# A change to a kernel

A Trainium2 kernel in raw Bass. Each change is traced through the code before it is run; then its result is given, and at the end why.

## The inputs

From the reference program:

~~~python
D_MODEL = 1024
BATCH = 1
SEQ = 512
DEPTH = 1
EPS = 1e-6
HG_HEADS = 8
HG_DK = 128
HG_DV = D_MODEL // HG_HEADS
HG_KW = HG_HEADS * HG_DK
HG_VW = HG_HEADS * HG_DV
HG_CHUNK = 32
CONV_WIDTH = D_MODEL
CONV_K = 31
IN_SIZES = (HG_KW, HG_KW, HG_VW, HG_VW, CONV_WIDTH, CONV_WIDTH, D_MODEL, D_MODEL)
IN_SPLITS = tuple(int(s) for s in np.cumsum(IN_SIZES)[:-1])
N_IN = sum(IN_SIZES)
PEER_HEADS = 8
PEER_NKEYS = 128
PEER_EXPERTS = PEER_NKEYS * PEER_NKEYS
PEER_DQ = 256
PEER_TOPK = 16
PEER_BLOCK = 128
DEPTH_2 = 2
N_MIXERS = 3
HEAD_DIM = 64
BLOCK = 128
D_FF = 4 * D_MODEL
A_HEADS = D_MODEL // HEAD_DIM
A_GROUPS = ((128, 1, 6), (512, 4, 5), (2048, 16, 5))
B_HEADS = D_MODEL // (2 * HEAD_DIM)
C_HEADS = D_MODEL // HEAD_DIM
C_KV_HEADS = 4
C_GROUP = C_HEADS // C_KV_HEADS
GRID_W = 64
ROPE_THETA = 10000.0
AXIS_ROPE_DIM = HEAD_DIM // 2
NUM_BUCKETS = 32
REL_MAX_DISTANCE = 1024
REL_BIAS_HEADS = A_HEADS
_drawn_inputs = setup_inputs
def setup_inputs(seed=0):
    out = dict(first_inputs(seed))
    for name, value in second_inputs(seed + 1).items():
        if name != "x":
            out[name + "_2"] = value
    return out
def setup_inputs(seed=0):
    import zlib
    import numpy as np
    out = dict(_drawn_inputs(seed))
    spreads = {}
    factors = {'ada_b': 2.876,
     'norm1_g': 6.731,
     'hg_norm_g': 8.0,
     'conv_b': 7.927,
     'conv_ln_g': 8.0,
     'conv_ln_b': 8.0,
     'norm2_g': 6.133,
     'norm_mix_g_2': 4.848,
     'norm_final_g_2': 8.237,
     'b_lambda_2': 4.903,
     'b_subln_g_2': 46.441,
     'norm_mlp_g_2': 3.424}
    for name, (base, spread) in spreads.items():
        noise = np.random.default_rng([zlib.crc32(name.encode()), seed]).standard_normal(out[name].shape)
        drawn = base * np.exp(spread * noise) if base else spread * noise
        out[name] = jnp.asarray(drawn.astype(out[name].dtype))
    for name, factor in factors.items():
        out[name] = (out[name] * factor).astype(out[name].dtype)
    return out
~~~

## The kernel

This version passes the check below. Parts that the changes do not touch are left out, as marked.

~~~python
from contextlib import ExitStack, contextmanager
import numpy as np
import concourse.bass as bass
from concourse import mybir
from concourse.alu_op_type import AluOpType as ALU
P = 128
T = 512
D = 1024
KT = D // P
TT = T // P
EPS = 1e-6
HEADS = 8
CONV_K = 31
LEVELS = (64, 32, 16, 8, 4, 2, 1)
# ... lines 15 to 17 left out
A_GROUPS = ((128, 1, 6), (512, 4, 5), (2048, 16, 5))
# ... lines 19 to 23 left out
LOWEST = -3.0e38
STRIP = T + (TT - 1) * P
RING = 4
BANKS = 4
# ... lines 28 to 40 left out
RS_HEAD, RS_LN, RS_B = 1, 9, 15
# ... lines 42 to 44 left out
        self.eng, self.sem, self.count, self.regs = eng, sem, 0, []
    def value(self):
        v = self.count
        for reg, per in self.regs:
# ... lines 49 to 55 left out
    def done(self, ins):
        self.mark(ins)
        self.wait()
    def wait_but_last(self):
        v = self.count - 1
        for reg, per in self.regs:
# ... lines 62 to 72 left out
def build(nc, panels, xT, cols, consts, lmask, keysT, oh, rel, blam, ada_rest, outT, gdram, adram, btab, strips_dram):
# ... lines 74 to 77 left out
    v_, s_, g_, t_ = nc.vector, nc.scalar, nc.gpsimd, nc.tensor
    ctx = ExitStack()
    with ctx:
# ... lines 81 to 87 left out
        def sem(name):
            return ctx.enter_context(nc.semaphore(name))
        ps = ctx.enter_context(nc.psum_tensor("ps", [P, 8, 512], F32))
        hT = sb("hT", [P, KT, T])
        BF16 = mybir.dt.bfloat16
        uT, uT_r = both("uT", [P, KT, T])
        ring, ring_r = both("ring", [P, RING, KT, P])
        high_w = sb("high_w", [P, RING, KT, P], F32R)
        sq, sq_r = both("sq", [P, KT, T])
        st = sb("st", [P, 4, T])
        ms, sr, rt, rstd = (st[:, n, :] for n in range(4))
# ... lines 99 to 105 left out
        with nc.sbuf_tensor("arena", [P, 27520], F32) as arena:
# ... lines 107 to 111 left out
        ident, iota = cst[:, 0:P], cst[:, P:2 * P]
        def view(at, *shape):
            n = int(np.prod(shape))
            a = arena[:, at:at + n]
            if len(shape) == 1:
                return a
            names = "abcd"[:len(shape)]
            return a.rearrange("p (" + " ".join(names) + ") -> p " + " ".join(names),
                               **{names[k]: shape[k] for k in range(1, len(shape))})
# ... lines 121 to 176 left out
        qT, kT = (view(4096 * n, KT, T) for n in range(2))
        qT_r = parts[0]
        vtok = view(8192, TT, D)
        pb = view(12288, 2, 2, TT, T)
        strip = view(20480, 2, STRIP)
        pt = view(22272, 2, TT, T)
        qs = sq[:, 3:5, :]
        ks = sq[:, 5:7, :]
        vf = view(22272, 2, T)
        vs = view(26368, 2, TT, P)
        zs = slot[:, :, 0:A_HEADS * TT].rearrange("p a (b c) -> p a b c", c=TT)
        wg = sb("wg", [P, 3, TT])
        gm = sb("gm", [P, 4, TT])
        nm = sb("nm", [P, 2, TT])
        rz = sb("rz", [P, 2, TT])
        mx = sb("mx", [P, 2, TT])
        zt = sb("zt", [P, 2, TT])
# ... lines 194 to 200 stand in the diff
        bank_free = [sem(f"bank_free{i}") for i in range(BANKS)]
        x_in, c_in, in_ready = sem("x_in"), sem("c_in"), sem("in_ready")
        dve_step, ones_set = sem("dve_step"), sem("ones_set")
        sq_ready, u_ready = sem("sq_ready"), sem("u_ready")
        stat_done, rs_ms, rs_sqrt = sem("stat_done"), sem("rs_ms"), sem("rs_sqrt")
# ... lines 206 to 227 left out
        vt_done, vt_sb = sem("vt_done"), sem("vt_sb")
        g_in = [sem(f"g_in{i}") for i in range(2)]
        hid_ready = [sem(f"hid_ready{i}") for i in range(3)]
        strip_in = [[sem(f"strip_in{s}{i}") for i in range(2)] for s in range(2)]
        att = []
# ... lines 233 to 240 stand in the diff
        def col(name, k=0):
            return cc[:, COLS[name] + k:COLS[name] + k + 1]
        @block.sync
        def _(sp):
            for j in range(RING):
                sp.dma_start(ring[:, j], panels[j]).then_inc(w_slot[j], 16)
            with sp.Fori(0, 8 * Q_END // RING - 1) as i:
# ... lines 248 to 251 left out
            sp.dma_start(outT, sq[:]).then_inc(out_done, 16)
            sp.wait_ge(out_done, 16)
        @block.tensor
        def _(pe):
            not_split = [8 * Q_HEADS]
            def start_panel(q8, j, split, unit=8):
                if unit == 4:
# ... lines 259 to 267 left out
            def panel(q8, j, x, n=T, unit=8, ready=None):
                split = isinstance(x, tuple)
                start_panel(q8, j, split, unit)
                out = ps[:, j % BANKS, 0:n]
                for k in range(KT):
                    if ready:
                        pe.wait_ge(ready[0], ready[1] + k + 1)
                    if split:
                        wh, wl = (w[:, j % RING, k, :] for w in (high_w, ring_r))
                        xh, xl = (part[:, k, :] for part in x)
                        t_.matmul(out, wh, xh, start=(k == 0), stop=False)
                        t_.matmul(out, wh, xl, start=False, stop=False)
                        last = t_.matmul(out, wl, xh, start=False, stop=(k == KT - 1))
                    else:
                        last = t_.matmul(out, ring[:, j % RING, k, :], x[:, k, 0:n], start=(k == 0), stop=(k == KT - 1))
                last.then_inc(gemm_done, 1)
            def panel_tok(q8, j, x):
                start_panel(q8, j, True)
                for tt in range(TT):
                    out = ps[:, j % BANKS, tt * P:(tt + 1) * P]
                    for k in range(KT):
# ... lines 289 to 292 left out
                        last = t_.matmul(out, xh, wl, start=False, stop=(k == KT - 1))
                last.then_inc(gemm_done, 1)
            def stat(idx, tiles, ready, at):
                if idx:
                    pe.wait_ge(rs_ms, idx)
                for k, tile in enumerate(tiles):
                    pe.wait_ge(ready, at + k + 1)
                    last = t_.matmul(ps[:, 4, :], ones[:], tile, start=(k == 0), stop=(k == len(tiles) - 1))
                last.then_inc(stat_done, 1)
            def normed(r):
                return u_ready, KT * r
            def square_sum(r, k):
                if k == 0 and r:
                    pe.wait_ge(rs_ms, RS_NORM[r])
                pe.wait_ge(sq_ready, KT * r + k + 1)
                ins = t_.matmul(ps[:, 4, :], ones[:], sq[:, k, :], start=(k == 0), stop=(k == KT - 1))
                if k == KT - 1:
                    ins.then_inc(stat_done, 1)
# ... lines 311 to 317 left out
            for tab in range(2):
                for half in range(2):
                    last = t_.matmul(ps[0:16, 4 + 2 * tab + half, :], rbs[:], ohs[:, tab, half * 512:half * 512 + 512],
                                     start=True, stop=True)
            last.then_inc(tab_done, 1)
# ... lines 323 to 326 left out
            def ada_columns(bank, sums):
                for o in range(8):
                    last = t_.matmul(ps[:, bank, o:o + 1], sums(o), ones[:, 0:1], start=True, stop=True)
                last.then_inc(ada_done, 1)
# ... lines 331 to 428 left out
            for k in range(KT):
                pe.wait_ge(cv_ready, k + 1)
                last = t_.matmul(ps[:, 6, :], ones[:], cv[:, k, :], start=(k == 0), stop=(k == KT - 1))
            last.then_inc(mean_done, 1)
# ... lines 433 to 447 left out
            for hp in range(16):
                if hp >= 4:
                    pe.wait_ge(sc_sb, hp - 3)
                for tt in range(TT):
                    last = t_.matmul(ps[:, hp % 4, tt * P:(tt + 1) * P], qpeer[:, hp, tt * P:(tt + 1) * P], ky[:, hp, :],
                                     start=True, stop=True)
                last.then_inc(sc_done, 1)
            pe.wait_ge(sc_sb, 16)
            for tt in range(TT):
# ... lines 457 to 460 left out
                for n in range(3):
                    last = t_.transpose(ps[:, 4, n * P:(n + 1) * P], slot[:, n, :], ident)
                last.then_inc(slot_tr, 1)
                with pe.Fori(0, 4) as c:
                    for j in range(4):
                        for par in range(2):
# ... lines 467 to 469 left out
                            for k in range(4):
                                last = t_.matmul(ps[:, 6 + par, k * P:(k + 1) * P], brng[:, 4 * par + k, :],
                                                 arng[:, 4 * par + k, :], start=True, stop=True)
                            last.then_inc(gmm_done, 1)
# ... lines 474 to 500 left out
            with pe.Fori(0, GROUPS // 2 - 1) as i:
# ... lines 502 to 505 left out
            def attention(s, r, q_qkv, q_wo):
                a = att[s]
                norm(r)
                for j in range(16):
                    panel(q_qkv + j // 8, j % 8, (uT_r, sq_r), ready=None if j else normed(r))
                def token_major(j):
# ... lines 512 to 514 left out
                    for tt in range(TT):
                        last = t_.transpose(ps[:, 4 + j % 2, tt * P:(tt + 1) * P], vf[:, j % 2, tt * P:(tt + 1) * P], ident)
                    last.then_inc(vt_done, 1)
                for j in range(8):
                    panel(q_qkv + 2, j, (uT_r, sq_r))
                    if j:
                        token_major(j - 1)
                token_major(7)
# ... lines 523 to 576 stand in the diff
                    logits(0, 0, 0)
                    logits(0, 0, 1)
# ... lines 579 to 599 stand in the diff
            hidden(1, Q_MLP_A, 4)
            attention(1, 5, Q_QKV_B, Q_WO_B)
            norm(6)
            hidden(2, Q_MLP_B, 4)
            norm(7)
        LAST = {1: Q_WOUT, 2: Q_PEER + 31, 4: Q_WO_A, 5: Q_MLP_A + 7, 6: Q_WO_B, 7: Q_MLP_B + 7}
        @block.scalar
        def _(act):
            for dst, src in ((cc[:], cols), (cst[:], consts), (ohs, oh), (rbs[:], rel), (lm, lmask),
                             (lam, blam)):
                act.dma_start(dst, src).then_inc(c_in, 16)
# ... lines 611 to 613 left out
            def high(q8, j):
                if isinstance(q8, int) and 8 * q8 + j >= 8 * Q_END:
                    return
                act.wait_ge(w_slot[j % RING], q8 * 32 + 16 * (j // RING + 1))
                s_.activation(high_w[:, j % RING], ring[:, j % RING], ACT.Copy).then_inc(hi_ready, 1)
            def root(idx, n):
                s_.activation(small[:, 94:95], ones[:, 0:1], ACT.Abs_reciprocal_sqrt).then_inc(warm, 1)
                act.wait_ge(warm, n + 1)
                act.wait_ge(rs_ms, idx + 1)
                s_.activation(rt[:], ms[:], ACT.Abs_reciprocal_sqrt).then_inc(rs_sqrt, 1)
            def square(r, k):
                if k == 0:
                    if r:
                        act.wait_ge(stat_done, RS_NORM[r])
# ... lines 628 to 633 left out
                s_.activation(sq[:, k, :], hT[:, k, :], ACT.Square).then_inc(sq_ready, 1)
# ... lines 635 to 646 left out
            def high_x(r):
                n = KT * SPLIT_NORM[r]
                if r < 2:
                    for k in range(KT):
                        act.wait_ge(upre, n + k + 1)
                        s_.activation(sq[:, k, :], sq[:, k, :], ACT.Identity,
                                      bias=ada[:, 24 * r + k:24 * r + k + 1]).then_inc(shifted, 1)
                for k in range(KT):
# ... lines 655 to 658 left out
                    s_.activation(uT_r[:, k, :], sq[:, k, :], ACT.Copy).then_inc(x_high, 1)
# ... lines 660 to 663 left out
            for n in range(4):
                s_.activation(gtab[:, n // 2, (n % 2) * 512:(n % 2) * 512 + 512], ps[0:16, 4 + n, :], ACT.Copy).then_inc(tab_sb, 1)
# ... lines 666 to 668 left out
            s_.activation(lbt[:, 0:16], lbt[:, 0:16], ACT.Exp).then_inc(lb_sem, 1)
# ... lines 670 to 677 left out
            def head_out(t):
                act.wait_ge(v_free, t * 1 + 3)
                act.wait_ge(og_ready, t * 1 + 2)
                s_.activation(ob[:], ps[:, 6, :], ACT.Copy).then_inc(o_copied, 1)
                act.wait_ge(o_copied, t * 1 + 2)
                s_.activation(osq[:], ob[:], ACT.Square).then_inc(osq_ready, 1)
            def head_root(t):
                act.wait_ge(rs_ms, t * 1 + (RS_HEAD + 1))
                s_.activation(rt[:], ms[:], ACT.Abs_reciprocal_sqrt).then_inc(rs_sqrt, 1)
# ... lines 687 to 835 left out
            def gates(g, par):
                for k in range(8):
                    act.dma_start(gi[:, par, k, :].rearrange("p (a t) -> p a t", a=TT),
                                  gdram[:, bass.ds(g * 8 + k, 1)].rearrange("a i j t -> j (i a) t")).then_inc(g_in[par], 16)
# ... lines 840 to 897 left out
            def attention(s, r, q_qkv):
                a = att[s]
                norm(r)
                def token_major(j):
                    act.wait_ge(vt_done, 8 * s + j + 1)
                    s_.activation(vtok[:, :, j * P:(j + 1) * P], ps[:, 4 + j % 2, :].rearrange("p (a b) -> p a b", a=TT),
                                  ACT.Copy).then_inc(vt_sb, 1)
                for j in range(24):
                    taken(q_qkv, j)
                    if j < 8:
                        ins = s_.activation(qT[:, j, :], ps[:, j % BANKS, :], ACT.Copy, scale=0.125)
                    elif j < 16:
                        ins = s_.activation(kT[:, j - 8, :], ps[:, j % BANKS, :], ACT.Copy)
                    else:
                        if j >= 18:
                            act.wait_ge(vt_done, 8 * s + j - 17)
                        ins = s_.activation(vf[:, j % 2, :], ps[:, j % BANKS, :], ACT.Copy)
                    ins.then_inc(bank_free[j % BANKS], 1)
                    high(q_qkv, j + 3)
                    if j > 16:
                        token_major(j - 17)
                token_major(7)
                if s == 0:
                    act.wait_ge(strips_out, 64)
# ... lines 922 to 957 stand in the diff
                    act.wait_ge(bank_free[b], 2 * (q_qkv + 3))
                act.wait_ge(vt_sb, 8 * s + 8)
                stage(0, 0)
# ... lines 961 to 1007 stand in the diff
            hidden(1, Q_MLP_A, 4)
            act.wait_ge(lb_sem, 3)
            s_.activation(lamc[:, 0:2], lamc[:, 0:2], ACT.Exp).then_inc(lb_sem, 1)
            attention(1, 5, Q_QKV_B)
# ... lines 1012 to 1016 left out
        def _(ve):
# ... lines 1018 to 1022 left out
            def carry_waits():
                ve.sem_inc(carried, 1)
            def newton(idx):
                ve.wait_ge(rs_sqrt, idx * 1 + 1)
                S.done(v_.scalar_tensor_tensor(out=rstd[:], in0=rt[:], scalar=-0.5, in1=rt[:], op0=ALU.mult, op1=ALU.mult))
                S.done(v_.tensor_tensor(rstd[:], rstd[:], ms[:], ALU.mult))
                S.done(v_.scalar_tensor_tensor(out=rstd[:], in0=rstd[:], scalar=1.5, in1=rt[:], op0=ALU.add, op1=ALU.mult))
            def rsqrt(idx, width, bank=4):
                ve.wait_ge(stat_done, idx * 1 + 1)
                v_.tensor_scalar(ms[:], ps[:, bank, :], 1.0 / width, EPS, ALU.mult, ALU.add).then_inc(rs_ms, 1)
                newton(idx)
            def split_to(high, low, src):
                S.done(v_.tensor_scalar(high, src, 1.0, None, ALU.mult))
                return v_.tensor_tensor(low, src, high, ALU.subtract)
            def norm(r, gain):
# ... lines 1038 to 1042 left out
                if r in SPLIT_NORM:
                    for k in range(KT):
                        ve.wait_ge(x_high, KT * SPLIT_NORM[r] + k + 1)
                        v_.tensor_tensor((sq_r if r else ulo)[:, k, :], sq[:, k, :], uT_r[:, k, :], ALU.subtract).then_inc(u_ready, 1)
# ... lines 1047 to 1054 left out
            v_.tensor_tensor(lbt[:, 8:16], l1, lbt[:, 16:24], ALU.subtract).then_inc(lb_sem, 1)
# ... lines 1056 to 1071 left out
            def ada_out(nth, bank):
                ve.wait_ge(ada_done, nth * 1 + 1)
                to = ada[:, 8 * nth:8 * nth + 8] if isinstance(nth, int) else ada[:, bass.ds(nth * 8, 8)]
                v_.tensor_tensor(to, ps[:, bank, 0:8], ada_bias(nth * 8), ALU.add).then_inc(ada_evac, 1)
            ve.wait_ge(silu_c, 1)
            for n in range(16):
                s, k = n // 8, n % 8
                ve.wait_ge(w_slot[n % RING], 16 * (n // RING + 1))
                rows = ring[:, n % RING].rearrange("p a b -> p (a b)")
                if k == 0:
                    ins = v_.tensor_scalar(ada_front[:, s, :], rows, small[:, 0:1], None, ALU.mult)
                else:
                    ve.wait_ge(gemm_done, n)
                    ins = v_.scalar_tensor_tensor(out=ada_front[:, s, :], in0=rows, scalar=small[:, k:k + 1], in1=ada_front[:, s, :],
                                                  op0=ALU.mult, op1=ALU.add)
                ins.then_inc(gemm_done, 1)
# ... lines 1088 to 1248 left out
            def residual(q8, j, gain=None):
# ... lines 1250 to 1253 left out
                else:
                    ins = v_.tensor_tensor(hT[:, j, :], ps[:, j % BANKS, :], hT[:, j, :], ALU.add)
# ... lines 1256 to 1266 left out
            for tt in range(TT):
                for hp in range(16):
                    if tt == 0:
                        ve.wait_ge(sc_sb, hp + 1)
                    ins = best(qpeer[:, hp, tt * P:(tt + 1) * P], srep[:], sc16[:, hp, :], ix16u[:, hp, :])
# ... lines 1272 to 1286 left out
                for s in range(2):
# ... lines 1288 to 1292 left out
                    v_.tensor_reduce(slot[:, s, :], o3, AX.X, ALU.add).then_inc(slot_ready, 1)
                    ve.wait_ge(slot_ready, tt * 3 + (s + 1))
                g3 = slot[:, 2, :].rearrange("p (h k) -> p h k", k=TOPK)
                v_.tensor_tensor(g3, tops[:], tops[:, :, 0:1].broadcast_to([P, PEER_HEADS, TOPK]), ALU.subtract).then_inc(gate_in, 1)
# ... lines 1297 to 1303 left out
                with ve.Fori(0, 16) as i:
                    for par in range(2):
                        ve.wait_ge(gmm_done, i * 2 + (tt * 32 + par + 1))
                        for k in range(4):
                            t = i * 8 + (4 * par + k)
                            ins = v_.tensor_scalar(arng[:, 4 * par + k, :], iota[:], slotT[:, 0, bass.ds(t, 1)],
                                                   slotT[:, 2, bass.ds(t, 1)], ALU.is_equal, ALU.mult)
                            ins = v_.tensor_scalar(brng[:, 4 * par + k, :], iota[:], slotT[:, 1, bass.ds(t, 1)], None, ALU.is_equal)
                        ins.then_inc(hot_ready, 1)
            def tile(s, g, j, par, stored=False):
# ... lines 1314 to 1322 left out
                split_to(hid[par][0][:, j, :], hid[par][1][:, j, :], gel[:, j % 4, :]).then_inc(hid_ready[s], 1)
# ... lines 1324 to 1349 left out
            with S.loop(GROUPS // 2 - 1, 32) as i:
                stored_down(i * 2 + (q + 1), i * 2 + 1, 1)
                stored_down(i * 2 + (q + 2), i * 2 + 2, 0)
            down(0, q + GROUPS - 1)
            norm(2, lambda k: col("final", k))
# ... lines 1355 to 1378 stand in the diff
                    S.mark(v_.tensor_copy(zs[:, 1, sl, :], zt[:, hh, :].unsqueeze(1)))
                def combine_b(n, par):
                    for qt in range(TT):
                        ve.wait_ge(a["p_ready"], n * 8 + (4 + qt + 1))
                        S.mark(v_.reciprocal(rz[:, 0, qt:qt + 1], zt[:, 0, qt:qt + 1]))
                        S.done(v_.reciprocal(rz[:, 1, qt:qt + 1], zt[:, 1, qt:qt + 1]))
                        S.mark(v_.tensor_scalar(pb[:, par, 0, qt, :], pb[:, par, 0, qt, :], rz[:, 0, qt:qt + 1], None, ALU.mult))
                        S.done(v_.tensor_scalar(rz[:, 1, qt:qt + 1], rz[:, 1, qt:qt + 1], lamc[:, 3:4], None, ALU.mult))
                        v_.scalar_tensor_tensor(out=pb[:, par, 0, qt, :], in0=pb[:, par, 1, qt, :], scalar=rz[:, 1, qt:qt + 1],
                                                in1=pb[:, par, 0, qt, :], op0=ALU.mult, op1=ALU.add).then_inc(a["pn_ready"], 1)
                def out_b(u, par):
                    rsqrt(u + RS_B, P, 7)
                    S.done(v_.scalar_tensor_tensor(out=rt[:], in0=sq[:, 1 + par, :], scalar=subc[:, 0:1], in1=rstd[:],
                                                   op0=ALU.mult, op1=ALU.mult))
                    sl = slice(u, u + 1) if isinstance(u, int) else bass.ds(u, 1)
                    split_to(uT_r[:, sl, :], qT_r[:, sl, :], rt.unsqueeze(1)).then_inc(a["oT_ready"], 1)
                if s == 0:
# ... lines 1396 to 1403 stand in the diff
                    S.done(v_.tensor_tensor(zs[:, 0], zs[:, 0], zs[:, 2], ALU.add))
                    S.done(v_.tensor_reduce(gm[:, 0, :], zs[:, 0].rearrange("p h q -> p q h"), AX.X, ALU.max))
                    v_.tensor_tensor(zs[:, 0], zs[:, 0], gm[:, 0, :].unsqueeze(1).broadcast_to([P, A_HEADS, TT]), ALU.subtract).then_inc(a["lse"], 1)
                    ve.wait_ge(a["lse"], 4)
                    h0 = 0
                    for g, (_, _, nh) in enumerate(A_GROUPS):
                        S.done(v_.tensor_reduce(wg[:, g, :], zs[:, 1, h0:h0 + nh, :].rearrange("p h q -> p q h"), AX.X, ALU.add))
                        S.done(v_.tensor_scalar(wg[:, g, :], wg[:, g, :], 1.0 / nh, None, ALU.mult))
                        h0 += nh
                    S.done(v_.tensor_tensor(gm[:, 1, :], wg[:, 0, :], wg[:, 1, :], ALU.add))
                    S.done(v_.tensor_tensor(gm[:, 1, :], gm[:, 1, :], wg[:, 2, :], ALU.add))
# ... lines 1415 to 1430 stand in the diff
                    combine_b(0, 0)
                    with S.loop(3, 58) as i:
                        units(i * 2 + 1, 1, 0)
                        units(i * 2 + 1, 1, 1)
                        combine_b(i * 2 + 1, 1)
                        out_b(i * 2, 0)
                        units(i * 2 + 2, 0, 0)
                        units(i * 2 + 2, 0, 1)
                        combine_b(i * 2 + 2, 0)
                        out_b(i * 2 + 1, 1)
                    units(7, 1, 0)
                    units(7, 1, 1)
# ... lines 1443 to 1451 left out
            S.done(v_.tensor_tensor(lamc[:, 2:3], lamc[:, 1:2], lamc[:, 0:1], ALU.subtract))
            S.done(v_.tensor_scalar(lamc[:, 3:4], lamc[:, 2:3], -LAMBDA_INIT, None, ALU.add))
# ... lines 1454 to 1460 left out
        def _(po):
# ... lines 1462 to 1469 left out
            with po.Fori(0, N_SPLIT // RING) as i:
                for j in range(RING):
                    po.wait_ge(hi_ready, i * RING + (j + 1))
                    g_.tensor_tensor(ring_r[:, j], ring[:, j], high_w[:, j], ALU.subtract).then_inc(lo_ready, 1)
def lay_out(inputs):
# ... lines 1475 to 1479 left out
        up = up.reshape(groups, 8, P, KT, P)
# ... lines 1481 to 1493 left out
    up = f["peer_u"][0].reshape(NKEYS, P, KT, P).transpose(0, 3, 2, 1)
    up, down = (w.reshape(16, 8, P, KT, P) for w in (up, pan(f["peer_v"][0])))
# ... lines 1496 to 1510 left out
    s_, t_ = np.arange(P)[:, None], np.arange(P)[None, :]
# ... lines 1512 to 1523 left out
    for g, (win, dil, nh) in enumerate(A_GROUPS):
# ... lines 1525 to 1552 left out
~~~

## The check

Each version is built for the chip and then run in the instruction-level simulator with its race detector on. The run must end, and the outputs must be finite and agree with the reference within bounds. A version can fail by a data race, a semaphore race, a deadlock, NaN or inf, wrong values, a read of memory that it has not written, or a refusal by the build. The simulator fills memory that was never written with NaN and refuses most reads of bytes that still belong to an earlier tile.

## Change 1, to the kernel above

~~~diff
--- before.py
+++ after.py
@@ -194,7 +194,6 @@
         lbt = sb("lbt", [P, 24])
         lamc = sb("lamc", [P, 4])
         subc = sb("subc", [P, 1])
-        alb = view(12288, 3, T)
         w_slot = [sem(f"w_slot{i}") for i in range(RING)]
         hi_ready, lo_ready = sem("hi_ready"), sem("lo_ready")
         gemm_done = sem("gemm_done")
@@ -233,8 +232,9 @@
         for s in range(2):
             att.append({n: sem(f"{n}_{s}") for n in (
                 "staged", "lg_done", "nm_ready", "p_ready", "pn_ready", "tr_done", "pt_ready", "av_done",
-                "o_ready", "oT_ready", "lse")})
-        al_ready, alb_done, alb_sb = sem("al_ready"), sem("alb_done"), sem("alb_sb")
+                "o_ready", "oT_ready", "lse", "v_staged")})
+        al_ready, alb_done, weighed = sem("al_ready"), sem("alb_done"), sem("weighed")
+        o_high = sem("o_high")
         bsq_ready = sem("bsq_ready")
         out_done, carried = sem("out_done"), sem("carried")
         block = ctx.enter_context(nc.Block())
@@ -523,54 +523,64 @@
                 pe.wait_ge(vt_sb, 8 * s + 8)
                 for b in range(BANKS):
                     pe.wait_ge(bank_free[b], 2 * (q_qkv + 3))
+                def logit(n, par, hh, qt):
+                    if qt == 0:
+                        pe.wait_ge(a["staged"], n * 2 + 2)
+                    if not (isinstance(n, int) and n * 8 + 4 * hh + qt < 4):
+                        pe.wait_ge(a["nm_ready"], n * 8 + (4 * hh + qt - 3))
+                    t_.matmul(ps[:, qt, :], qs[64 * hh:64 * hh + 64, par, qt * P:(qt + 1) * P],
+                              ks[64 * hh:64 * hh + 64, par, :], start=True, stop=True).then_inc(a["lg_done"], 1)
+                def turn(par, src, u, qt):
+                    pe.wait_ge(a["pn_ready"], u * 4 + (qt + 1))
+                    pe.wait_ge(a["pt_ready"], u * 4 + (qt + 1))
+                    for kt in range(TT):
+                        last = t_.transpose(ps[:, 4 + qt % 2, kt * P:(kt + 1) * P],
+                                            pb[:, par, src, qt, kt * P:(kt + 1) * P], ident)
+                    last.then_inc(a["tr_done"], 1)
+                def weighted(n, par, hh, u, kt):
+                    if kt == 0:
+                        pe.wait_ge(a["pt_ready"], u * 4 + 6)
+                        pe.wait_ge(a["o_ready"], u * 1 + 1)
+                        pe.wait_ge(a["v_staged"], n * 1 + 1)
+                    ins = t_.matmul(ps[:, 6 + (hh if s == 0 else 0), :], vs[:, par, kt, :], pt[:, hh if s == 0 else par, kt, :],
+                                    start=(kt == 0), stop=(kt == TT - 1))
+                    if kt == TT - 1:
+                        ins.then_inc(a["av_done"], 1)
                 def logits(n, par, hh):
-                    pe.wait_ge(a["staged"], n * 3 + 3)
                     for qt in range(TT):
-                        if not (isinstance(n, int) and n * 8 + 4 * hh + qt < 4):
-                            pe.wait_ge(a["nm_ready"], n * 8 + (4 * hh + qt - 3))
-                        t_.matmul(ps[:, qt, :], qs[64 * hh:64 * hh + 64, par, qt * P:(qt + 1) * P],
-                                  ks[64 * hh:64 * hh + 64, par, :], start=True, stop=True).then_inc(a["lg_done"], 1)
+                        logit(n, par, hh, qt)
                 def values(n, par, hh, u, src):
                     for qt in range(TT):
-                        pe.wait_ge(a["pn_ready"], u * 4 + (qt + 1))
-                        pe.wait_ge(a["pt_ready"], u * 4 + (qt + 1))
-                        for kt in range(TT):
-                            last = t_.transpose(ps[:, 4 + qt % 2, kt * P:(kt + 1) * P],
-                                                pb[:, par, src, qt, kt * P:(kt + 1) * P], ident)
-                        last.then_inc(a["tr_done"], 1)
-                    pe.wait_ge(a["pt_ready"], u * 4 + 6)
-                    pe.wait_ge(a["o_ready"], u * 1 + 1)
-                    bank = 6 + (hh if s == 0 else 0)
+                        turn(par, src, u, qt)
                     for kt in range(TT):
-                        last = t_.matmul(ps[:, bank, :], vs[:, par, kt, :], pt[:, hh if s == 0 else par, kt, :],
-                                         start=(kt == 0), stop=(kt == TT - 1))
-                    last.then_inc(a["av_done"], 1)
+                        weighted(n, par, hh, u, kt)
+                def quarters(i, c, more=True, before=True):
+                    for qt in range(TT):
+                        if more:
+                            logit(i * 2 + (c + 1) // 2, (c + 1) // 2 % 2, (c + 1) % 2, qt)
+                        if before:
+                            weighted(i * 2 + (c - 1) // 2, (c - 1) // 2 % 2, (c - 1) % 2, i * 4 + (c - 1), qt)
+                        turn(c // 2 % 2, c % 2, i * 4 + c, qt)
                 def bstat(u):
                     pe.wait_ge(rs_ms, u * 1 + RS_B)
                     pe.wait_ge(bsq_ready, u * 1 + 1)
                     t_.matmul(ps[:, 7, :], ones[:], sq[:, 0, :], start=True, stop=True).then_inc(stat_done, 1)
                 if s == 0:
                     logits(0, 0, 0)
+                    quarters(0, 0, before=False)
                     with pe.Fori(0, 3) as i:
-                        logits(i * 2, 0, 1)
-                        values(i * 2, 0, 0, i * 4, 0)
-                        logits(i * 2 + 1, 1, 0)
-                        values(i * 2, 0, 1, i * 4 + 1, 1)
-                        logits(i * 2 + 1, 1, 1)
-                        values(i * 2 + 1, 1, 0, i * 4 + 2, 0)
-                        logits(i * 2 + 2, 0, 0)
-                        values(i * 2 + 1, 1, 1, i * 4 + 3, 1)
-                    logits(6, 0, 1)
-                    values(6, 0, 0, 12, 0)
-                    logits(7, 1, 0)
-                    values(6, 0, 1, 13, 1)
-                    logits(7, 1, 1)
-                    values(7, 1, 0, 14, 0)
-                    values(7, 1, 1, 15, 1)
+                        for c in range(1, 5):
+                            quarters(i, c)
+                    quarters(3, 1)
+                    quarters(3, 2)
+                    quarters(3, 3, more=False)
+                    for kt in range(TT):
+                        weighted(7, 1, 1, 15, kt)
                     pe.wait_ge(al_ready, 1)
+                    pe.wait_ge(a["o_ready"], 18)
                     for g in range(3):
                         for qt in range(TT):
-                            last = t_.matmul(ps[:, g, qt * P:(qt + 1) * P], wg[:, g, qt:qt + 1].to_broadcast([P, P]), ident,
+                            last = t_.matmul(ps[:, 5 + g, qt * P:(qt + 1) * P], wg[:, g, qt:qt + 1].to_broadcast([P, P]), ident,
                                              start=True, stop=True)
                     last.then_inc(alb_done, 1)
                 else:
@@ -579,21 +589,20 @@
                     with pe.Fori(0, 3) as i:
                         logits(i * 2 + 1, 1, 0)
                         logits(i * 2 + 1, 1, 1)
-                        values(None, 0, 0, i * 2, 0)
+                        values(i * 2, 0, 0, i * 2, 0)
                         bstat(i * 2)
                         logits(i * 2 + 2, 0, 0)
                         logits(i * 2 + 2, 0, 1)
-                        values(None, 1, 0, i * 2 + 1, 0)
+                        values(i * 2 + 1, 1, 0, i * 2 + 1, 0)
                         bstat(i * 2 + 1)
                     logits(7, 1, 0)
                     logits(7, 1, 1)
-                    values(None, 0, 0, 6, 0)
+                    values(6, 0, 0, 6, 0)
                     bstat(6)
-                    values(None, 1, 0, 7, 0)
+                    values(7, 1, 0, 7, 0)
                     bstat(7)
-                pe.wait_ge(a["oT_ready"], 8)
                 for j in range(8):
-                    panel(q_wo, j, (uT_r, qT_r))
+                    panel(q_wo, j, (uT_r, qT_r), ready=None if j else (a["oT_ready"], 0))
                     behind(4 if s == 0 else 6, j)
             attention(0, 3, Q_QKV_A, Q_WO_A)
             norm(4)
@@ -922,36 +931,59 @@
                 def strips(u, hh):
                     act.dma_start(strip[:, hh:hh + 1, :], strips_dram[bass.ds(u + s * A_HEADS, 1)].rearrange("u p y -> p u y"))\
                        .then_inc(strip_in[s][hh], 16)
+                def exp(n, par, hh, qt):
+                    act.wait_ge(a["nm_ready"], n * 8 + (4 * hh + qt + 1))
+                    s_.activation(pb[:, par, hh, qt, :], pb[:, par, hh, qt, :], ACT.Exp, bias=nm[:, hh, qt:qt + 1],
+                                  accum_out=zt[:, hh, qt:qt + 1]).then_inc(a["p_ready"], 1)
+                def turned(to, u, qt):
+                    act.wait_ge(a["tr_done"], u * 4 + (qt + 1))
+                    s_.activation(pt[:, to, :, qt * P:(qt + 1) * P],
+                                  ps[:, 4 + qt % 2, :].rearrange("p (a b) -> p a b", a=TT), ACT.Copy).then_inc(a["pt_ready"], 1)
                 def exps(n, par, hh, more=True):
                     for qt in range(TT):
-                        act.wait_ge(a["nm_ready"], n * 8 + (4 * hh + qt + 1))
-                        s_.activation(pb[:, par, hh, qt, :], pb[:, par, hh, qt, :], ACT.Exp, bias=nm[:, hh, qt:qt + 1],
-                                      accum_out=zt[:, hh, qt:qt + 1]).then_inc(a["p_ready"], 1)
+                        exp(n, par, hh, qt)
                     if more:
                         strips(n * 2 + (hh + 2), hh)
-                def values(n, par, hh, u):
+                def out_a(n, hh, u):
+                    act.wait_ge(a["av_done"], u * 1 + 1)
+                    rows = slice(64 * hh, 64 * hh + 64)
+                    s_.activation(qT[rows, bass.ds(n, 1), :] if not isinstance(n, int) else qT[rows, n:n + 1, :],
+                                  ps[rows, 6 + hh, :], ACT.Copy).then_inc(a["o_ready"], 1)
+                def values_b(par, u):
                     for qt in range(TT):
-                        act.wait_ge(a["tr_done"], u * 4 + (qt + 1))
-                        s_.activation(pt[:, hh if s == 0 else par, :, qt * P:(qt + 1) * P],
-                                      ps[:, 4 + qt % 2, :].rearrange("p (a b) -> p a b", a=TT), ACT.Copy).then_inc(a["pt_ready"], 1)
+                        turned(par, u, qt)
                     act.wait_ge(a["av_done"], u * 1 + 1)
-                    if s == 0:
-                        rows = slice(64 * hh, 64 * hh + 64)
-                        s_.activation(qT[rows, bass.ds(n, 1), :] if not isinstance(n, int) else qT[rows, n:n + 1, :],
-                                      ps[rows, 6 + hh, :], ACT.Copy).then_inc(a["o_ready"], 1)
-                    else:
-                        s_.activation(sq[:, 1 + par, :], ps[:, 6, :], ACT.Copy).then_inc(a["o_ready"], 1)
-                        act.wait_ge(a["o_ready"], u * 1 + 2)
-                        act.wait_ge(stat_done, u * 1 + RS_B)
-                        s_.activation(sq[:, 0, :], sq[:, 1 + par, :], ACT.Square).then_inc(bsq_ready, 1)
-                        act.wait_ge(rs_ms, u * 1 + (RS_B + 1))
-                        s_.activation(rt[:], ms[:], ACT.Abs_reciprocal_sqrt).then_inc(rs_sqrt, 1)
-                def stage(n, par):
+                    s_.activation(sq[:, 1 + par, :], ps[:, 6, :], ACT.Copy).then_inc(a["o_ready"], 1)
+                    act.wait_ge(a["o_ready"], u * 1 + 2)
+                    act.wait_ge(stat_done, u * 1 + RS_B)
+                    s_.activation(sq[:, 0, :], sq[:, 1 + par, :], ACT.Square).then_inc(bsq_ready, 1)
+                    act.wait_ge(rs_ms, u * 1 + (RS_B + 1))
+                    s_.activation(rt[:], ms[:], ACT.Abs_reciprocal_sqrt).then_inc(rs_sqrt, 1)
+                def stage_qk(n, par):
                     sl = slice(n, n + 1) if isinstance(n, int) else bass.ds(n, 1)
                     s_.activation(qs[:, par:par + 1, :], qT[:, sl, :], ACT.Copy).then_inc(a["staged"], 1)
                     s_.activation(ks[:, par:par + 1, :], kT[:, sl, :], ACT.Copy).then_inc(a["staged"], 1)
+                def stage_v(n, par):
                     vsl = slice(n * P, n * P + P) if isinstance(n, int) else bass.ds(n * P, P)
-                    s_.activation(vs[:, par], vtok[:, :, vsl], ACT.Copy).then_inc(a["staged"], 1)
+                    s_.activation(vs[:, par], vtok[:, :, vsl], ACT.Copy).then_inc(a["v_staged"], 1)
+                def stage(n, par):
+                    stage_qk(n, par)
+                    stage_v(n, par)
+                def quarters(i, c, more=True, fetch_more=True, old=True, staging=True):
+                    n, u = i * 2 + c // 2, i * 4 + c
+                    for qt in range(TT):
+                        if more:
+                            exp(i * 2 + (c + 1) // 2, (c + 1) // 2 % 2, (c + 1) % 2, qt)
+                        if qt == 0 and old:
+                            out_a(i * 2 + (c - 2) // 2, c % 2, i * 4 + (c - 2))
+                        turned(c % 2, u, qt)
+                        if qt == 1 and staging:
+                            if c % 2:
+                                stage_v(i * 2 + (c + 1) // 2, (c + 1) // 2 % 2)
+                            else:
+                                stage_qk(i * 2 + c // 2 + 1, (c // 2 + 1) % 2)
+                    if more and fetch_more:
+                        strips(i * 4 + (c + 3), (c + 1) % 2)
                 strips(0, 0)
                 strips(1, 1)
                 for b in range(BANKS):
@@ -961,47 +993,38 @@
                 stage(1, 1)
                 if s == 0:
                     exps(0, 0, 0)
+                    quarters(0, 0, old=False, staging=False)
+                    quarters(0, 1, old=False, staging=False)
                     with act.Fori(0, 3) as i:
-                        exps(i * 2, 0, 1)
-                        values(i * 2, 0, 0, i * 4)
-                        exps(i * 2 + 1, 1, 0)
-                        values(i * 2, 0, 1, i * 4 + 1)
-                        stage(i * 2 + 2, 0)
-                        exps(i * 2 + 1, 1, 1)
-                        values(i * 2 + 1, 1, 0, i * 4 + 2)
-                        exps(i * 2 + 2, 0, 0)
-                        values(i * 2 + 1, 1, 1, i * 4 + 3)
-                        stage(i * 2 + 3, 1)
-                    exps(6, 0, 1)
-                    values(6, 0, 0, 12)
-                    exps(7, 1, 0, more=False)
-                    values(6, 0, 1, 13)
-                    exps(7, 1, 1, more=False)
-                    values(7, 1, 0, 14)
-                    values(7, 1, 1, 15)
+                        for c in range(2, 6):
+                            quarters(i, c, fetch_more=True)
+                    quarters(3, 2, fetch_more=False, staging=False)
+                    quarters(3, 3, more=False, staging=False)
                     act.wait_ge(a["lse"], 1)
                     s_.activation(zs[:, 2], zs[:, 1], ACT.Ln).then_inc(a["lse"], 1)
+                    out_a(7, 0, 14)
                     act.wait_ge(a["lse"], 3)
                     s_.activation(zs[:, 1], zs[:, 0], ACT.Exp).then_inc(a["lse"], 1)
-                    act.wait_ge(alb_done, 1)
-                    for g in range(3):
-                        s_.activation(alb[:, g, :], ps[:, g, :], ACT.Copy).then_inc(alb_sb, 1)
+                    out_a(7, 1, 15)
+                    for k in range(KT):
+                        act.wait_ge(weighed, k + 1)
+                        s_.activation(uT_r[:, k, :], qT[:, k, :], ACT.Copy).then_inc(o_high, 1)
                 else:
                     exps(0, 0, 0)
                     exps(0, 0, 1)
                     with act.Fori(0, 3) as i:
                         exps(i * 2 + 1, 1, 0)
                         exps(i * 2 + 1, 1, 1)
-                        values(None, 0, 0, i * 2)
+                        values_b(0, i * 2)
                         stage(i * 2 + 2, 0)
                         exps(i * 2 + 2, 0, 0)
                         exps(i * 2 + 2, 0, 1)
-                        values(None, 1, 0, i * 2 + 1)
+                        values_b(1, i * 2 + 1)
                         stage(i * 2 + 3, 1)
                     exps(7, 1, 0, more=False)
                     exps(7, 1, 1, more=False)
-                    values(None, 0, 0, 6)
-                    values(None, 1, 0, 7)
+                    values_b(0, 6)
+                    values_b(1, 7)
             attention(0, 3, Q_QKV_A)
             last_before(4, Q_WO_A)
             norm(4)
@@ -1355,24 +1378,34 @@
             def attention(s, r):
                 a = att[s]
                 norm(r, lambda k: col("mix0" if s == 0 else "mix1", k))
-                def units(n, par, hh):
+                def strip_wait(n, hh):
                     if isinstance(n, int):
                         ve.wait_ge(strip_in[s][hh], 16 * (n + 1))
                     else:
                         ve.wait_ge(strip_in[s][hh], n * 16 + 16)
+                def unit(n, par, hh, qt):
+                    ve.wait_ge(a["lg_done"], n * 8 + (4 * hh + qt + 1))
+                    carry_waits()
+                    S.done(v_.tensor_tensor_reduce(out=pb[:, par, hh, qt, :], in0=ps[:, qt, :],
+                                                   in1=strip[:, hh, P * (3 - qt):P * (3 - qt) + T], scale=1.0, scalar=LOWEST,
+                                                   op0=ALU.add, op1=ALU.max, accum_out=mx[:, hh, qt:qt + 1]))
+                    v_.tensor_scalar(nm[:, hh, qt:qt + 1], mx[:, hh, qt:qt + 1], -1.0, None, ALU.mult).then_inc(a["nm_ready"], 1)
+                def units(n, par, hh):
+                    strip_wait(n, hh)
                     for qt in range(TT):
-                        ve.wait_ge(a["lg_done"], n * 8 + (4 * hh + qt + 1))
-                        carry_waits()
-                        S.done(v_.tensor_tensor_reduce(out=pb[:, par, hh, qt, :], in0=ps[:, qt, :],
-                                                       in1=strip[:, hh, P * (3 - qt):P * (3 - qt) + T], scale=1.0, scalar=LOWEST,
-                                                       op0=ALU.add, op1=ALU.max, accum_out=mx[:, hh, qt:qt + 1]))
-                        v_.tensor_scalar(nm[:, hh, qt:qt + 1], mx[:, hh, qt:qt + 1], -1.0, None, ALU.mult).then_inc(a["nm_ready"], 1)
-                def scale_a(n, par, hh):
+                        unit(n, par, hh, qt)
+                def scale(n, par, hh, qt):
+                    ve.wait_ge(a["p_ready"], n * 8 + (4 * hh + qt + 1))
+                    S.done(v_.reciprocal(rz[:, hh, qt:qt + 1], zt[:, hh, qt:qt + 1]))
+                    v_.tensor_scalar(pb[:, par, hh, qt, :], pb[:, par, hh, qt, :], rz[:, hh, qt:qt + 1], None,
+                                     ALU.mult).then_inc(a["pn_ready"], 1)
+                def head_a(n, par, hh):
+                    strip_wait(n, hh)
                     for qt in range(TT):
-                        ve.wait_ge(a["p_ready"], n * 8 + (4 * hh + qt + 1))
-                        S.done(v_.reciprocal(rz[:, hh, qt:qt + 1], zt[:, hh, qt:qt + 1]))
-                        v_.tensor_scalar(pb[:, par, hh, qt, :], pb[:, par, hh, qt, :], rz[:, hh, qt:qt + 1], None,
-                                         ALU.mult).then_inc(a["pn_ready"], 1)
+                        unit(n, par, hh, qt)
+                        if qt:
+                            scale(n, par, hh, qt - 1)
+                    scale(n, par, hh, TT - 1)
                     h = n * 2 + hh
                     sl = slice(h, h + 1) if isinstance(h, int) else bass.ds(h, 1)
                     v_.tensor_copy(zs[:, 0, sl, :], mx[:, hh, :].unsqueeze(1))
@@ -1396,8 +1429,7 @@
                     with S.loop(4, 4 * 9) as i:
                         for par in range(2):
                             for hh in range(2):
-                                units(i * 2 + par, par, hh)
-                                scale_a(i * 2 + par, par, hh)
+                                head_a(i * 2 + par, par, hh)
                     S.wait()
                     ve.sem_inc(a["lse"], 1)
                     ve.wait_ge(a["lse"], 2)
@@ -1415,16 +1447,21 @@
                     S.done(v_.reciprocal(gm[:, 2, :], gm[:, 1, :]))
                     S.done(v_.tensor_scalar(gm[:, 2, :], gm[:, 2, :], float(len(A_GROUPS)), None, ALU.mult))
                     v_.tensor_tensor(wg[:], wg[:], gm[:, 2, :].unsqueeze(1).broadcast_to([P, 3, TT]), ALU.mult).then_inc(al_ready, 1)
-                    ve.wait_ge(alb_sb, 3)
+                    ve.wait_ge(alb_done, 1)
                     ve.wait_ge(a["o_ready"], 18)
-                    h = 0
-                    for g, (_, _, nh) in enumerate(A_GROUPS):
-                        for _ in range(nh):
-                            rows = slice(64 * (h % 2), 64 * (h % 2) + 64)
-                            S.done(v_.tensor_tensor(qT[rows, h // 2, :], qT[rows, h // 2, :], alb[rows, g, :], ALU.mult))
-                            if h % 2:
-                                split_to(uT_r[:, h // 2, :], qT_r[:, h // 2, :], qT[:, h // 2, :]).then_inc(a["oT_ready"], 1)
-                            h += 1
+                    group_of = [g for g, (_, _, nh) in enumerate(A_GROUPS) for _ in range(nh)]
+                    for k in range(KT):
+                        g0, g1 = group_of[2 * k], group_of[2 * k + 1]
+                        if g0 == g1:
+                            v_.tensor_tensor(qT[:, k, :], qT[:, k, :], ps[:, 5 + g0, :], ALU.mult).then_inc(weighed, 1)
+                        else:
+                            v_.tensor_tensor(qT[0:64, k, :], qT[0:64, k, :], ps[0:64, 5 + g0, :], ALU.mult)
+                            v_.tensor_tensor(qT[64:P, k, :], qT[64:P, k, :], ps[64:P, 5 + g1, :], ALU.mult).then_inc(weighed, 1)
+                        if k:
+                            ve.wait_ge(o_high, k)
+                            v_.tensor_tensor(qT_r[:, k - 1, :], qT[:, k - 1, :], uT_r[:, k - 1, :], ALU.subtract).then_inc(a["oT_ready"], 1)
+                    ve.wait_ge(o_high, KT)
+                    v_.tensor_tensor(qT_r[:, 7, :], qT[:, 7, :], uT_r[:, 7, :], ALU.subtract).then_inc(a["oT_ready"], 1)
                 else:
                     units(0, 0, 0)
                     units(0, 0, 1)
~~~

### Trace

1. The hunks in order.
- Declarations: `alb` (arena 12288) and `alb_sb` go. `v_staged` per attention, `weighed` and `o_high` come.
- PE: `staged` is counted 2 per pair. `logit`, `turn` and `weighted` are interleaved by `quarters`. The group weights go to banks 5 to 7 instead of 0 to 2. The output panel waits `oT_ready` tile by tile.
- PE, second attention: `values` gets a real pair number.
- ACT: `exp`, `turned`, `out_a`, `stage_qk` and `stage_v` are woven into `quarters`, and the `strips` prefetch moves to its end. `uT_r` is now written by ACT.
- DVE: `head_a` interleaves `unit` and `scale`. The tail reads PSUM banks 5 to 7 directly and subtracts after `o_high`.

2. Counts of staging. `stage(0,0)` and `stage(1,1)` give `staged` 4 and `v_staged` 2. ACT runs quarters 0 and 1 before its loop, then `range(2, 6)` for i = 0..2, which is quarters 2 to 13, then 14 and 15. Even c calls `stage_qk(i*2 + c//2 + 1, ...)`: i=0 gives pairs 2 and 3, i=1 gives 4 and 5, i=2 gives 6 and 7. Odd c calls `stage_v` for the same pairs. The totals are 16 and 8. PE asks `n * 2 + 2` = 16 and `n * 1 + 1` = 8 at n=7. The counts agree.

3. Can `stage_qk` overwrite `qs` while PE reads it? Pair 2 is staged in quarter 2 into half 0. Pair 0's last logits are unit 1, and quarter 0 ran `exp` on unit 1, waiting `nm_ready` up to 8. DVE gives that only after `lg_done` 8. For `vs`, `stage_v(2, 0)` is in quarter 3 at qt 1, after `out_a` of unit 1 waited `av_done` 2. In quarter 13, `out_a` of unit 11 precedes `stage_v(7, 1)`. Both overwrites are ordered.

4. Is there a cycle? PE quarter u: `logit(u+1, qt)` needs `nm_ready` of unit u; `weighted(u-1)` needs every `turned(u-1)`; `turn(u, qt)` needs `pn_ready`. First trip: DVE finishes head 0 without any unit 1 logit, since `scale(0,0,0,qt)` needs only the four exps that ACT issues first. ACT quarter 0 then asks `nm_ready` 5, which needs `lg_done` 5, PE's first instruction of quarter 0. In head 1, `unit` qt=2 needs `lg_done` 7, which follows `turn(0,1)` on PE, needing `pn_ready` 2, already given. Steady trip u=6: ACT's `out_a` of unit 4 needs `av_done` 5, from PE quarter 5. PE's `weighted` of unit 5 wants `o_ready` 6; the final wait of 18 for sixteen copies implies a start of 2, so copies 0 to 3 suffice, and `out_a(3)` is in ACT quarter 5. Last: unit 15 needs `v_staged` 8 and `o_ready` 16, both reached. No cycle appears.

5. PSUM banks. `weighted(u-1)` fills bank 6 + (u-1)%2 while `out_a(u-2)` reads the other. Its groups stay open across transposes into 4 and 5 and logits into 0 to 3; the Trainium skill (PSUM page) makes the cleared zone one bank, so the interleaving does not clear another group's bits. The group weights in banks 5 to 7 follow `pe.wait_ge(a["o_ready"], 18)`, which covers 6 and 7. Bank 5's last reader, `turned` of unit 15, is covered by the `pt_ready` 66 wait in `weighted`.

6. `pt` and `pb`. `turned(u)` rewrites the `pt` half of unit u-2 after `out_a(u-2)` waited its `av_done`. `unit` of u+4 rewrites the `pb` part of u only after a PE logit issued behind `turn(u)`. Both hold.

7. The DVE loop constant `4 * 9`: per head, four S.done in `unit`, four in `scale` and one S.mark on `zs`, which is nine. It matches.

8. The tail. Heads split 6, 5, 5, so only k=5 (heads 10 and 11) takes the two-instruction arm, with 64-partition halves that start alike. Each multiply has one PSUM input, which is legal. ACT copies tile k after `weighed` k+1. DVE subtracts tile k-1 after `o_high` k, which also orders its own write of `qT`. The panel then waits `oT_ready` k+1, with eight increments in each attention. The tail closes.

9. Strips. `quarters` ends with `strips(i * 4 + (c + 3), (c + 1) % 2)`. Quarter 0 fetches 3, quarter 1 fetches 4, quarter 2 fetches 5. For i=2: c=2 gives 13, c=3 gives 14, c=4 gives 15, and c=5 gives 16. Is a strip 16 wanted? Attention 0 has units 0 to 15. The removed code stopped at 15: `exps(6, 0, 1)` fetched it, and both `exps(7, ...)` had `more=False`. The new loop passes `fetch_more=True` even on its last trip; only quarter 14 is guarded. So one extra DMA runs.

10. Is it out of bounds? With s=0 the index is 16, the first strip of the second attention (`u + s * A_HEADS`), so the read is in range, and `strips_out` 64 is awaited before. Its target is `strip[:, 0]`, arena 20480 to 21376. Does it meet DVE's reading of strip 14 there? No: ACT issues it after `exp` of unit 14 waited all four `nm_ready`. Can its increments meet the wait of 128? No: that wait was passed before the issue.

11. Who waits for this DMA to end? It brings `strip_in[0][0]` to 144. The largest wait is `16 * (n + 1)` or `n * 16 + 16` at n=7, which is 128. No printed line asks 144. Then attention 1 calls `strips(0, 0)`, writing the same bytes `strip[:, 0]` under `strip_in[1][0]`, and DVE reads them after only that semaphore's 16. The DMA page of the Trainium skill says two DMAs through the same engine or queue are not ordered, and only the full completion count proves a landing. Both come from ACT's queue, so issue order does not separate the two writes. The views used by the MLP between them are left out; they could overlap the range earlier.

12. Weighing. Deadlock, bank conflicts and wrong counts were not found. The stray write carries the very bytes of strip 16, so values would likely stay right. What remains is an unwaited DMA write into memory that is written and read again, present on every schedule. The forecast is a data race on `strip[:, 0]`. The doubt is whether the detector treats two DMAs of one queue as ordered, or whether a left-out line waits for this one.

Verdict before the run: it fails with a data race (chance of passing: 21 in 100).

### Result

The version failed with a data race.

~~~text
RaceCondition: Single-core race (core 0)
WRITE(arena) without proper synchronization with prior op WRITE(arena) that updates strip_in00 to 144, but this WRITE only waited on strip_in00 >= 128. Both are SDMA packets (numbered per (queue, engine) ring, over the whole run, in the order their producers registered them): prior is packets on HWDGE queue of Activation (qActDynamicHW) engines 0,1,2,3,4,5,6,7,8,9,10,11,12,13,14,15 (#461 on engine 0); current is packets on HWDGE queue of Activation (qActDynamicHW) engines 0,1,2,3,4,5,6,7,8,9,10,11,12,13,14,15 (#462 on engine 0): same ring (engine 0), but no packet from #461 up to (not includin [cut]
Prior Instruction I-14444 : ACT DMACopy out=[dt.float32@arena_set+20480:[[27520, 128], [1, 896]], R64[Activation_bcreg0_lo:Activation_bcreg0_hi]] in=[dt.float32@strips_dram_set:R[Activation_tmp_14442][[896, 128], [1, 896]], R64[Activation_bcreg0_lo:Activation_bcreg0_hi]] queue=qActDynamicHW mode=Copy oob_is_err=True cce_op=AluOpType.bypass single_packet=False ant_dge_precooked=True  update:S[strip_in00]+=16
Current Instruction I-14976 : ACT DMACopy out=[dt.float32@arena_set+20480:[[27520, 128], [1, 896]]] in=[dt.float32@strips_dram_set+1835008:[[896, 128], [1, 896]]] queue=qActDynamicHW mode=Copy oob_is_err=True cce_op=AluOpType.bypass single_packet=False ant_dge_precooked=True  update:S[strip_in10]+=16
~~~

## Trying a fix

Steps 9 to 11 found it: I-14444 is the last trip's strip 16 fetch, raising `strip_in00` to 144; I-14976, attention 1's first fetch into arena 20480, has waited only for 128. Quarter 13 must not fetch; quarters 5 and 9, emitted by the same line, must.

~~~diff
--- before.py
+++ after.py
@@ -995,8 +995,9 @@
                     exps(0, 0, 0)
                     quarters(0, 0, old=False, staging=False)
-                    quarters(0, 1, old=False, staging=False)
+                    quarters(0, 1, fetch_more=False, old=False, staging=False)
                     with act.Fori(0, 3) as i:
+                        strips(i * 4 + 4, 0)
                         for c in range(2, 6):
-                            quarters(i, c, fetch_more=True)
+                            quarters(i, c, fetch_more=c < 5)
                     quarters(3, 2, fetch_more=False, staging=False)
                     quarters(3, 3, more=False, staging=False)
~~~

Strips 4, 8 and 12 are now fetched at the loop's top, exactly where quarters 1, 5 and 9 ended, so ACT's order is unchanged except that strip 16 is gone. `strip_in[0][0]` ends at 8 * 16 = 128, which DVE waits for at pair 7. No semaphore loses a needed increment. The remaining risk is a fault the early stop hid: the tail's tile-by-tile `oT_ready` waits in attention 1, or its `v_staged` counts, which agree on paper. Chance of passing: 85 in 100.

The patched version passed the check.

The pass bears out the cause and shows no second fault behind it in the simulator; the patched version was not run on a chip. This is a cure: the stray DMA is gone, no wait is added, and ACT issues its other instructions in the same order, so the weaving of quarters is kept whole. A wait for 144 before attention 1's first fetch would order the two writes too, but would keep a useless DMA.

## Why change 1 failed

The deciding rule is on the DMA page of the Trainium skill: two DMAs on one queue are not ordered, and only the full completion count proves a landing. In the earlier kernel `exps(7, 1, 0, more=False)` and `exps(7, 1, 1, more=False)` issued no fetch, so strip 15 was the last.

On a chip the pair is equally unordered, but both write strip 16: its source is 16 × 128 × 896 = 1835008, so this pair alone leaves equal bytes. Whether a late landing hits other data in that arena range between the attentions rests on left-out lines.

The trace in hindsight. Steps 9 to 11 decided it, and they hold on the index, the count and the second write. A slip, in step 9: "only quarter 14 is guarded"; quarter 15 fetches nothing either, through `more=False`. It changes nothing. The result settles step 12's doubts: the detector did not take these two DMAs of one queue as ordered, and no left-out line waited for 144 before the second write. Step 11's remark on the views of the MLP rested on left-out lines and stays open. The patched version passed, so no second fault showed.

To carry over. When a prefetch is moved into a rolled loop, compute its index on the last trip and match each semaphore's total increments with its largest wait; a DMA left over can be unordered with the next write of its buffer, even on the same queue.
